# A change to a kernel

A Trainium2 kernel in raw Bass. Each change is traced through the code before it is run; then its result is given, and at the end why.

## The inputs

From the reference program:

~~~python
D_MODEL = 1024
BATCH = 1
SEQ = 1024
DEPTH = 1
N_META = 16
DN_HEAD_DIM = 128
DN_HEADS = D_MODEL // DN_HEAD_DIM
DN_KEY_DIM = DN_HEADS * DN_HEAD_DIM
DN_VAL_DIM = DN_HEADS * DN_HEAD_DIM
QKV_DIM = 2 * DN_KEY_DIM + DN_VAL_DIM
DN_CONV = 4
CHUNK = 64
LEAD_PAD = (-N_META) % CHUNK
POOL_GROUPS = 4
POOL_WINDOWS = (2, 4, 8, 16)
POOL_GROUP_DIM = D_MODEL // 8
POOL_WIDTH = POOL_GROUPS * POOL_GROUP_DIM
POOL_OUT_GROUP = D_MODEL // POOL_GROUPS
N_BRANCHES = 2
SPLIT_SIZES = (QKV_DIM, DN_VAL_DIM, DN_HEADS, DN_HEADS, POOL_WIDTH, N_BRANCHES * D_MODEL)
IN_DIM = QKV_DIM + DN_VAL_DIM + 2 * DN_HEADS + POOL_WIDTH + N_BRANCHES * D_MODEL
D_FF = 256 * ((8 * D_MODEL // 3 + 255) // 256)
FFN_CONV = 3
NORM_EPS = 1e-6
kernel_name = 'hybrid_gdn_pool_meta_block'
_drawn_inputs = setup_inputs
def setup_inputs(seed: int = 0) -> dict:
    key = jax.random.key(seed)
    ks = jax.random.split(key, 16)
    f32 = jnp.float32
    def normal(k, shape, scale):
        return jax.random.normal(k, shape, f32) * scale
    x = normal(ks[0], (BATCH, SEQ, D_MODEL), 1.0)
    meta_tokens = normal(ks[1], (N_META, D_MODEL), 1.0)
    norm_mix = 1.0 + normal(ks[2], (DEPTH, D_MODEL), 0.02)
    w_in = normal(ks[3], (DEPTH, D_MODEL, IN_DIM), D_MODEL ** -0.5)
    conv_qkv = normal(ks[4], (DEPTH, DN_CONV, QKV_DIM), DN_CONV ** -0.5)
    a_log = jnp.log(jax.random.uniform(ks[5], (DEPTH, DN_HEADS), f32, 1.0, 16.0))
    dt = jnp.exp(jax.random.uniform(ks[6], (DEPTH, DN_HEADS), f32, math.log(1e-3), math.log(1e-1)))
    dt_bias = dt + jnp.log(-jnp.expm1(-dt))
    head_norm = 1.0 + normal(ks[7], (DEPTH, DN_HEAD_DIM), 0.02)
    w_pool = normal(ks[8], (DEPTH, POOL_GROUPS, POOL_GROUP_DIM, POOL_OUT_GROUP), POOL_GROUP_DIM ** -0.5)
    pool_scale = 1.0 + normal(ks[9], (DEPTH, D_MODEL), 0.02)
    w_out = normal(ks[10], (DEPTH, D_MODEL, D_MODEL), D_MODEL ** -0.5)
    norm_ffn = 1.0 + normal(ks[11], (DEPTH, D_MODEL), 0.02)
    w_up = normal(ks[12], (DEPTH, D_MODEL, 2 * D_FF), D_MODEL ** -0.5)
    conv_ffn = normal(ks[13], (DEPTH, FFN_CONV, 2 * D_FF), FFN_CONV ** -0.5)
    w_down = normal(ks[14], (DEPTH, D_FF, D_MODEL), D_FF ** -0.5)
    norm_final = 1.0 + normal(ks[15], (D_MODEL,), 0.02)
    return {'x': x, 'meta_tokens': meta_tokens, 'norm_mix': norm_mix, 'w_in': w_in,
            'conv_qkv': conv_qkv, 'a_log': a_log, 'dt_bias': dt_bias, 'head_norm': head_norm,
            'w_pool': w_pool, 'pool_scale': pool_scale, 'w_out': w_out, 'norm_ffn': norm_ffn,
            'w_up': w_up, 'conv_ffn': conv_ffn, 'w_down': w_down, 'norm_final': norm_final}
def setup_inputs(seed=0):
    import zlib
    import numpy as np
    out = dict(_drawn_inputs(seed))
    spreads = {}
    factors = {'norm_mix': 3.842,
     'head_norm': 27.535,
     'pool_scale': 22.164,
     'norm_ffn': 15.14,
     'norm_final': 8.173}
    for name, (base, spread) in spreads.items():
        noise = np.random.default_rng([zlib.crc32(name.encode()), seed]).standard_normal(out[name].shape)
        drawn = base * np.exp(spread * noise) if base else spread * noise
        out[name] = __import__('jax').numpy.asarray(drawn.astype(out[name].dtype))
    for name, factor in factors.items():
        out[name] = (out[name] * factor).astype(out[name].dtype)
    return out
~~~

## The kernel

This version passes the check below. Parts that the changes do not touch are left out, as marked.

~~~python
from contextlib import ExitStack
import numpy as np
import concourse.bass as bass
from concourse import mybir
F32 = mybir.dt.float32
F32R = mybir.dt.float32r
ACT = mybir.ActivationFunctionType
ALU = mybir.AluOpType
AX_X = mybir.AxisListType.X
P = 128
D = 1024
SEQ = 1024
META = 16
KT = D // P
T = META + SEQ
HEADS = 8
CH = 128
# ... lines 18 to 23 left out
QKV_TILES = 3 * HEADS
# ... lines 25 to 35 left out
BLOCKS = [(0, 346), (346, 346), (692, T - 692)]
OBLOCKS = [(i * (TO // 3), TO // 3) for i in range(3)]
SUB = 16
BLKS = CH // SUB
# ... lines 40 to 46 stand in the diff
W_POOL = W_QKV + QKV_TILES
W_WPOOL = W_POOL + 4
W_ZG = W_WPOOL + 1
W_OUT = W_ZG + 3 * HEADS
# ... lines 51 to 54 left out
SLOTS = 3
# ... lines 56 to 64 left out
R_CONV, R_PSC, R_HN, R_CF = 0, 96, 104, 105
def constants():
    c = np.zeros((P, C_ALL), np.float32)
    r = np.arange(P)
# ... lines 69 to 78 stand in the diff
    return c
REC = ["P1", "V", "O", "SU", "OT"]
STEPS = ["P1", "TKN", "V", "TKB", "GROW", "KK", "TQ", "TKG", "O", "SU", "QK", "TQD", "OT"]
DOUBLING = []
for _n in range(len(LEVELS)):
    DOUBLING += [f"X{_n}", f"Y{_n}"]
STEPS += DOUBLING
LAST_Y = DOUBLING[-1]
TOP_X = DOUBLING[-2]
HALF = CH // 2
SQ = CH // 4
assert LEVELS == [SQ // 2, SQ, HALF] and SQ == 32
PREP_STEPS = [s for s in STEPS if s not in REC and s not in DOUBLING]
FORM = {"TKN": ("kn", 0), "TKB": ("kb", 1), "TQ": ("qn", 0), "TKG": ("kg", 1), "TQD": ("qd", 0)}
# ... lines 93 to 99 stand in the diff
assert [s for s in FIRST_PLAN if isinstance(s, str)] == PREP_STEPS
OUT_PLAN = [("unit", n, b) for b in range(3) for n in range(3)]
OUT_PLAN += [("unit", n, b) for n in (3, 4) for b in range(3)]
OUT_PLAN += [("unit", n, 0) for n in (5, 6, 7)]
OUT_PLAN += [("unit", 5, 1), ("back", 0), ("unit", 6, 1), ("forth", 0), ("back", 1)]
for _j, _unit in enumerate([("unit", 7, 1), ("unit", 5, 2), ("unit", 6, 2), ("unit", 7, 2), ("up", 0, 0),
# ... lines 106 to 122 left out
def hybrid_block(nc, x, meta_tokens, norm_mix, w_in, conv_qkv, a_log, dt_bias, head_norm, w_pool,
                 pool_scale, w_out, norm_ffn, w_up, conv_ffn, w_down, norm_final, consts, out):
    with ExitStack() as ctx:
        def sem(name):
            return ctx.enter_context(nc.semaphore(name))
# ... lines 128 to 143 left out
        cst = at("cst", [P, C_ALL], F32)
# ... lines 145 to 156 left out
        def plan(items, start=region):
            made, offset = [], start
            for name, shape, dt in items:
                size = 4 * int(np.prod(shape[1:]))
                made.append(at(name, shape, dt, offset))
                offset += size + (-size % 32)
            end[0] = offset
            return made
# ... lines 165 to 170 left out
            ("gtok", [P, NCH * HEADS], F32), ("gtmp", [P, 3, NCH * HEADS], F32)], end[0])
        after_gtmp = end[0]
        p_hi, p_lo, ybs = plan([
            ("p_hi", [P, 4, T], F32R), ("p_lo", [P, 4, T], F32R), ("ybs", [P, 2, TO], F32)], after_gtmp)
# ... lines 175 to 192 stand in the diff
            + [("ht", [P, KT, TO], F32)])
        yz, yg, yo = (yz0, yz1), (yg0, yg1), (yo0, yo1)
        h2, h2m = plan([("h2", [P, KT, D], F32), ("h2m", [HALO, D], F32)])
        after_h2 = end[0]
        xg, xv, cg, cv, sg = plan([
# ... lines 198 to 206 left out
        db = ctx.enter_context(nc.psum_tensor("db", [P, 4, 512], F32))
        mb = ctx.enter_context(nc.psum_tensor("mb", [P, 512], F32))
        qkv_d = nc.dram_tensor("qkv_d", [NCH * P, QKV_TILES * P], F32, kind="Internal").ap()
# ... lines 210 to 221 stand in the diff
            return f.unsqueeze(2).broadcast_to([P, n, P])
        def factor(kind, c):
            return fac[:, kind, bass.ds(c, 1), :].rearrange("p o h -> p (o h)")
        def first(n):
            return isinstance(n, int) and n == 0
        s_const = sem("s_const")
        s_zero = sem("s_zero")
# ... lines 229 to 260 left out
        s_spill = sem("s_spill")
# ... lines 262 to 273 left out
        s_ps = {n: sem(f"s_ps_{n}") for n in STEPS}
        s_ev = {n: sem(f"s_ev_{n}") for n in STEPS}
        s_bst = sem("s_bst")
        s_blk = sem("s_blk")
        s_sol = sem("s_sol")
        s_sst = sem("s_sst")
# ... lines 280 to 285 stand in the diff
        s_on = sem("s_on")
        s_ot = sem("s_ot")
        s_za = sem("s_za")
# ... lines 289 to 324 left out
        def heads(m, h):
            return m[:, h * HEADS // 2:(h + 1) * HEADS // 2, :]
        def dbank(name, h):
            return db[:, 2 * (STEPS.index(name) % 2) + h, :].rearrange("p (m c) -> p m c", m=HEADS // 2)
        def side(m):
            return slice(m % 2 * HALF, m % 2 * HALF + HALF)
        def tbank(b, n):
            return db[:, b, :].rearrange("p (k c) -> p k c", k=4)[:, :, 0:n]
        block = ctx.enter_context(nc.Block())
        @block.sync
        def _(sp):
            def load_w(n, src, i=0, per=3, wide=False):
                if n >= SLOTS:
                    sp.wait_ge(s_wlo, n - SLOTS + 1 + per * i)
                dst = w_raw[:, n % SLOTS, :]
                if not wide:
                    dst = dst.rearrange("p (k c) -> p k c", k=KT)
                sp.dma_start(dst, src).then_inc(s_w[n % SLOTS], 16)
# ... lines 343 to 345 left out
            sp.dma_start(gmix[0:META, :], norm_mix.broadcast_to([META, D])).then_inc(s_gmix, 16)
            sp.dma_start(xt[:, 1, :], x[0, 0:P, :]).then_inc(s_x[1], 16)
            sp.dma_start(gmix[META:, :], norm_mix.broadcast_to([P - META, D])).then_inc(s_gmix, 16)
            sp.dma_start(cst[:, C_ID:C_ID + P], consts[:, C_ID:C_ID + P]).then_inc(s_const, 16)
# ... lines 350 to 356 left out
            sp.dma_start(cst[:, P:], consts[:, P:]).then_inc(s_const, 16)
# ... lines 358 to 360 left out
            load_w(W_QKV + QKV_TILES - 1, cols(w_in, (QKV_TILES - 1) * P))
            for q, g in enumerate(GROUPS):
                load_w(W_POOL + q, cols(w_in, POOL_COL + g * P))
            sp.wait_ge(s_wlo, W_WPOOL - SLOTS + 1)
            sp.dma_start(w_raw[:, W_WPOOL % SLOTS, :].rearrange("p (g d) -> p g d", g=4),
                         w_pool[0].rearrange("g p d -> p g d")).then_inc(s_w[W_WPOOL % SLOTS], 16)
# ... lines 367 to 396 stand in the diff
            sp.dma_start(yl[:, :], yb_d[0:P, :]).then_inc(s_yl, 16)
            sp.wait_ge(s_form["qd"], 1)
            sp.wait_ge(s_vb, 1)
            load_tk(1)
            with sp.Fori(0, HEADS - 1) as i:
# ... lines 402 to 408 left out
                sp.dma_start(yl[:, :], yb_d[bass.ds(P + P * i, P), :]).then_inc(s_yl, 16)
# ... lines 410 to 412 left out
            def load_y(b, src, dst):
                o, w = OBLOCKS[b]
                sp.dma_start(dst[b % 2][:, :, :], src[:, o:o + w].rearrange("(k p) t -> p k t", p=P)
                             ).then_inc((s_ygin if dst is yg else s_yin)[b % 2], 16)
# ... lines 417 to 421 left out
            sp.wait_ge(s_ev["QK"], 2 * NCH)
            sp.wait_ge(s_ps["TQD"], 2 * NCH)
# ... lines 424 to 426 left out
            sp.wait_ge(s_ps[LAST_Y], 2 * (NCH - 1))
# ... lines 428 to 430 left out
            sp.wait_ge(s_ps["O"], 2 * NCH)
# ... lines 432 to 441 left out
            sp.dma_start(gffn[:, :], norm_ffn.broadcast_to([P, D])).then_inc(s_gffn, 16)
# ... lines 443 to 470 left out
        def _(pool):
            pool.memset(tiny[:, :], 0.0)
            pool.drain()
            pool.memset(eps_t, EPS).then_inc(s_zero, 1)
            pool.memset(prow[:, :, :], 0.0)
            pool.memset(ab_beta[:, :], 0.0)
            pool.memset(ab_g[:, :], 0.0).then_inc(s_zero, 1)
            pool.wait_ge(s_zero, 2)
# ... lines 479 to 481 left out
            def rows(v):
                return v.rearrange("o (i p) -> (o i) p", p=P)
            cf = conv_ffn.rearrange("o j (i p) -> (o j i) p", p=P)
            for dst, src in ((prow[0:R_PSC, 0, :], conv_qkv.rearrange("o j (i p) -> (o j i) p", p=P)),
# ... lines 486 to 488 left out
                pool.dma_start(dst, src).then_inc(s_prow, 16)
            def w_low(n, i=0, per=3):
                pool.wait_ge(s_whi, n + 1 + per * i)
                pool.tensor_tensor(w_lo[:, n % SLOTS, :], w_raw[:, n % SLOTS, :],
                                   w_hi[:, n % SLOTS, :].bitcast(F32), ALU.subtract).then_inc(s_wlo, 1)
# ... lines 494 to 497 left out
            pool.memset(pb[:, 0:16], 0.0).then_inc(s_zero, 1)
# ... lines 499 to 508 left out
            def mask(c):
                pool.tensor_tensor(nmx[:, :, :], per_head(factor(GCUM, c)),
                                   over_heads(cst[:, C_NEG:C_NEG + P]), ALU.add).then_inc(s_nm, 1)
            def state_parts(c):
                pool.tensor_tensor(kd[:, :, :], tk[:, HEADS:2 * HEADS, :], per_head(factor(FKD, c)),
# ... lines 514 to 528 stand in the diff
                    pool.tensor_tensor(out, low[:, j, j + 1:].unsqueeze(2).broadcast_to([n, rest, j + 1]),
                                       inv[:, j, 0:j + 1].unsqueeze(1).broadcast_to([n, rest, j + 1]), ALU.mult)
                    pool.drain()
                    t = pool.tensor_tensor(inv[:, j + 1:, 0:j + 1], inv[:, j + 1:, 0:j + 1], out, ALU.subtract)
                    if j < SUB - 2:
# ... lines 534 to 544 stand in the diff
            pool.wait_ge(s_yb[1], 16 * 4)
            pool.memset(gs[:, 0:1], 0.0).then_inc(s_yg, 16)
            pool.wait_ge(s_tk, 16)
            state_parts(0)
            for h in range(2):
                pool.memset(heads(st, h), 0.0).then_inc(s_ev["SU"], 1)
            with pool.Fori(0, HEADS) as i:
                pool.wait_ge(s_ev[LAST_Y], 2 * i + 2)
                mask(i + 1)
                substitute(i + 1)
                pool.wait_ge(s_ps["SU"], 2 * i + 2)
                pool.wait_ge(s_ps["OT"], 2 * i + 2)
# ... lines 557 to 570 left out
        def _(pe):
# ... lines 572 to 591 left out
            pe.wait_ge(s_const, 16)
# ... lines 593 to 635 left out
            for g in range(4):
                project(W_POOL + g, U_POOL + 3 * g)
                if g == 0:
                    turn(QKV_TILES - 1)
                    pe.wait_ge(s_const, 32)
# ... lines 641 to 652 left out
            def project_pool(q):
# ... lines 654 to 656 left out
                ws = slice(g * 2 * P + (j % 2) * P, g * 2 * P + (j % 2 + 1) * P)
                w1, w2 = (v[:, W_WPOOL % SLOTS, ws] for v in (w_hi, w_lo))
                for b, (o, w) in enumerate(OBLOCKS):
                    pe.wait_ge(s_gfree, U_WPOOL - 3 + 3 * j + b + 1)
                    u1, u2 = (v[:, g, OFF + o:OFF + o + w] for v in (p_hi, p_lo))
# ... lines 662 to 677 stand in the diff
                def product(a, b):
                    return lambda o, m: pe.matmul(o, a[:, m, :], b[:, m, :], start=True, stop=True)
                done = {n: (s_ev[n], 2 * (c - 1) if n in DOUBLING and n != LAST_Y else 2 * c) for n in STEPS}
                if name in FORM:
# ... lines 682 to 684 left out
                elif name == "GROW":
                    pe.wait_ge(s_gcp, c + 1)
                    each([], lambda o, m: pe.transpose(o, gcur[:, m:m + 1].broadcast_to([P, P]), ident))
                elif name == "KK":
                    each([done["TKN"], done["TKB"]], product(knt, kbt))
# ... lines 690 to 724 stand in the diff
                        pe.matmul(o, qdt[:, m, :], st[:, m, :], start=True, stop=False)
                        return pe.matmul(o, qkm[:, m, :], vv[:, m, :], start=False, stop=True)
                    each([done["V"], done["QK"], done["TQD"]], both)
                elif name == "SU":
# ... lines 729 to 735 left out
            pe.wait_ge(s_tm, QKV_TILES)
# ... lines 737 to 742 left out
            pe.wait_ge(s_ev["QK"], 2)
            pe.wait_ge(s_ev["TQD"], 2)
# ... lines 745 to 758 left out
            with pe.Fori(0, HEADS) as i:
                for k, name in enumerate(STEPS):
                    held = same_banks(name, STEPS[:k])
                    c = i if name in REC else i + 1
                    if not held:
                        freed = (LAST_Y, 2 * i)
                    elif held[-1] in REC:
                        freed = (held[-1], 2 * i + 2 if held[-1] == "SU" else 2 * i)
                    else:
                        freed = (held[-1], 2 * i if held[-1] in DOUBLING else 2 * i + 2)
# ... lines 769 to 861 left out
        def _(act):
# ... lines 863 to 988 left out
            for g, group in enumerate(GROUPS):
                act.wait_ge(s_g, 3 * (W_POOL + g))
                w_high(W_POOL + g + 2)
                for b, (o, w) in enumerate(BLOCKS):
# ... lines 993 to 995 left out
                    act.activation(px[:, 16 + o:16 + o + w], gb[:, b, 0:w], ACT.Copy).then_inc(s_gfree, 1)
# ... lines 997 to 1001 left out
                act.activation(p_hi[:, group, :], pool_out(group)[:, 16:], ACT.Copy).then_inc(s_phi, 1)
# ... lines 1003 to 1018 left out
            def copy_halves(name, dst, c):
                for h in range(2):
                    act.wait_ge(s_ps[name], 2 * c + h + 1)
                    act.activation(heads(dst, h), dbank(name, h), ACT.Copy).then_inc(s_ev[name], 1)
            def act_step(name, c):
# ... lines 1024 to 1027 left out
                elif name == "TQD":
                    copy_halves(name, qdt, c)
                elif name == "TKG":
                    copy_halves(name, kgt, c)
                elif name == "GROW":
# ... lines 1033 to 1038 stand in the diff
                    for h in range(2):
                        act.wait_ge(s_ps[name], 2 * c + h + 1)
                        act.activation(heads(ots, h), dbank(name, h), ACT.Square).then_inc(s_osq, 1)
                        act.activation(heads(orx, h), dbank(name, h), ACT.Copy).then_inc(s_ev[name], 1)
# ... lines 1043 to 1045 left out
                elif name == "OT":
                    copy_halves(name, ots, c)
                    act.wait_ge(s_ev[name], 2 * c + 2)
                    act.dma_start(ot_d[:, bass.ds(c * P, P)].rearrange("(h d) t -> d h t", d=P),
                                  ots[:, :, :]).then_inc(s_ot, 16)
            act.wait_ge(s_spill, 16 * QKV_TILES)
# ... lines 1052 to 1056 left out
            def gates(u, i):
                t, b = divmod(u, 3)
                o, w = OBLOCKS[b]
                if t == 0:
                    act.wait_ge(s_z, 3 * i + b + 1)
                    act.activation(zs[:, o:o + w], gb[:, b, 0:w], ACT.Sigmoid).then_inc(s_zsig, 1)
                else:
                    if t == 1:
                        act.wait_ge(s_yg, 16 * i + 16)
                    elif b == 0:
                        act.wait_ge(s_zg, i + 1)
                        act.dma_start(za_d[bass.ds(i * P, P), :], zs[:, :]).then_inc(s_za, 16)
                    act.wait_ge(s_g, U_ZG + 6 * i + 3 * (t - 1) + b + 1)
                    act.activation(gs[:, o:o + w], gb[:, b, 0:w], ACT.Sigmoid).then_inc(s_gfree, 1)
                if b == 2:
                    w_high(W_ZG + 3 + t, i)
                if u == 8:
                    act.wait_ge(s_gg, i + 1)
                    act.dma_start(yg_d[bass.ds(i * P, P), :], gs[:, :]).then_inc(s_yg, 16)
# ... lines 1076 to 1084 left out
            def y_high(b):
                o, w = OBLOCKS[b]
                for hf in range(2):
                    ks = slice(4 * hf, 4 * hf + 4)
                    act.wait_ge(s_y1, 2 * b + hf + 1)
                    act.activation(u_hi[:, ks, o:o + w], yo[b % 2][:, ks, :], ACT.Copy).then_inc(s_yhi, 1)
            def high2(j):
                n, c0 = (HALO, 0) if j == 0 else (P, HALO + (j - 1) * P)
                for h in range(2):
                    act.wait_ge(s_hnt, 2 * j + h + 1)
                    act.activation(u_hi[:, 4 * h:4 * h + 4, c0:c0 + n], tbank(2 + h, n), ACT.Copy).then_inc(s_u2hi, 1)
# ... lines 1096 to 1123 left out
            def take(j, before, i=0):
                dst = xg if j % 2 == 0 else xv
# ... lines 1126 to 1180 left out
        def _(dve):
            def drain():
                dve.drain()
# ... lines 1184 to 1192 left out
            for j in range(KT + 1):
# ... lines 1194 to 1196 left out
                for h in range(2):
                    dve.wait_ge(s_uhi, 2 * j + h + 1)
                    dst = slice(4 * h, 4 * h + 4), slice(c0, c0 + n)
# ... lines 1200 to 1237 left out
            def cumulate():
# ... lines 1239 to 1243 left out
                drain()
                dve.tensor_tensor(gtmp[:, 0, :], mb[:, 360:360 + NCH * HEADS], gflat(GCUM), ALU.subtract).then_inc(s_gsb, 1)
            def factors():
                dve.wait_ge(s_exp, 1)
                dve.reciprocal(ssq[:, 0:2 * HEADS, :], ssq[:, 0:2 * HEADS, :])
                drain()
# ... lines 1250 to 1257 left out
                drain()
                dve.tensor_tensor(fac[:, FQD], fac[:, FQ], eg, ALU.mult)
                dve.tensor_tensor(fac[:, FKG], fac[:, FKB], eg, ALU.mult).then_inc(s_fac, 1)
                drain()
            def scaled(f, n, src, kind, c):
                dve.tensor_tensor(form[:, n], tk[:, src * HEADS:(src + 1) * HEADS, :], per_head(factor(kind, c)),
                                  ALU.mult).then_inc(s_form[f], 1)
# ... lines 1265 to 1269 left out
            for q, g in enumerate(GROUPS):
# ... lines 1271 to 1273 left out
                src = px
                for k in range(g + 1):
                    dst = (pa, pb)[k % 2]
                    dve.tensor_tensor(dst[:, 16:], src[:, 16:], src[:, 16 - 2 ** k:16 + T - 2 ** k], ALU.add)
                    drain()
                    src = dst
                dst = pool_out(g)
                dve.tensor_scalar(dst[:, 16:], src[:, 16:], 1.0 / WINDOWS[g], None, ALU.mult)
                drain()
                dve.tensor_tensor(dst[:, 16:32], dst[:, 16:32], cst[:, C_INV + 16 * g:C_INV + 16 * g + 16], ALU.mult)
                drain()
                dve.tensor_tensor(dst[:, 16:], dst[:, 16:], px[:, 16:], ALU.subtract).then_inc(s_pw, 1)
                dve.wait_ge(s_phi, q + 1)
                dve.tensor_tensor(p_lo[:, g, :], dst[:, 16:], p_hi[:, g, :].bitcast(F32),
                                  ALU.subtract).then_inc(s_plo, 1)
                drain()
# ... lines 1290 to 1293 left out
                elif q == 2:
                    forms_first(0)
            def halves(name, turns, op, out_sem):
# ... lines 1297 to 1304 stand in the diff
                elif name == "TKB":
                    halves(name, c, lambda h: dve.tensor_copy(heads(kbt, h), dbank(name, h)), s_ev[name])
                elif name == "GROW":
                    dve.wait_ge(s_nm, c + 1)
                    halves(name, c, lambda h: dve.tensor_tensor(heads(ex, h), dbank(name, h), heads(nmx, h),
                                                                ALU.subtract), s_ev[name])
                elif name == "KK":
                    for h in range(2):
                        dve.wait_ge(s_dec, 2 * c + h + 1)
                        dve.wait_ge(s_ps[name], 2 * c + h + 1)
                        dve.tensor_tensor(heads(at_m, h), dbank(name, h), heads(ex, h), ALU.mult).then_inc(s_ev[name], 1)
                    scaled("qn", 0, 0, FQ, c)
                    scaled("kg", 1, 1, FKG, c)
                elif name == "TQ":
                    dve.wait_ge(s_ps[name], 2 * c + 2)
                    scaled("qd", 0, 0, FQD, c)
# ... lines 1321 to 1326 stand in the diff
                        for m in range(2):
                            t = dve.tensor_copy(heads(nmx, h)[HALF:, m::2, 0:HALF],
                                                dbank(name, h)[side(m), m::2, 0:HALF])
                        t.then_inc(s_ev[name], 1)
                elif name == LAST_Y:
                    for h in range(2):
                        dve.wait_ge(s_ps[name], 2 * (c - 1) + h + 1)
# ... lines 1334 to 1367 stand in the diff
                    halves(name, c, lambda h: dve.tensor_tensor(heads(orx, h), heads(vb, h), dbank(name, h),
                                                                ALU.subtract), s_ev[name])
                elif name == "O":
                    dve.wait_ge(s_ps[name], 2 * c + 2)
                    dve.tensor_tensor(st[:, :, :], st[:, :, :], per_head(factor(EGT, c)), ALU.mult)
                    dve.wait_ge(s_osq, 2 * c + 2)
                    dve.tensor_reduce(oss, ots[:, :, :], AX_X, ALU.add).then_inc(s_oss, 1)
                elif name == "SU":
                    drain()
# ... lines 1377 to 1380 left out
            def output_scale(c):
                dve.wait_ge(s_ort, c + 1)
                dve.reciprocal(orr, orr)
                drain()
                dve.wait_ge(s_ev["O"], 2 * c + 2)
                dve.tensor_tensor(orx[:, :, :], orx[:, :, :], per_head(orr), ALU.mult).then_inc(s_on, 1)
            for name in PREP_STEPS:
# ... lines 1388 to 1394 stand in the diff
                if t == 0:
                    dve.wait_ge(s_zsig, 3 * i + b + 1)
                    dve.scalar_tensor_tensor(zs[:, o:o + w], zs[:, o:o + w], gain(R_HN, 1), gb[:, b, 0:w],
                                             ALU.mult, ALU.mult).then_inc(s_zfree, 1)
                elif u == 5:
                    dve.wait_ge(s_gfree, U_ZG + 6 * i + 3)
                    dve.tensor_tensor(zs[:, :], zs[:, :], gs[:, :], ALU.mult).then_inc(s_zg, 1)
                elif u == 8:
                    dve.wait_ge(s_gfree, U_ZG + 6 * i + 6)
                    dve.wait_ge(s_yl, 16 * i + 16)
                    dve.tensor_tensor(gs[:, :], gs[:, :], yl[:, :], ALU.mult).then_inc(s_gg, 1)
            dve.wait_ge(s_ev["SU"], 2)
# ... lines 1407 to 1421 left out
            dve.tensor_reduce(oss, ots[:, :, :], AX_X, ALU.add).then_inc(s_oss, 1)
            output_scale(NCH - 1)
            def y_low(b):
# ... lines 1425 to 1429 left out
                drain()
                for ks in FEATURE_HALVES:
                    dve.tensor_tensor(yo[s][:, ks, :], yo[s][:, ks, :], yg[s][:, ks, :], ALU.add).then_inc(s_y1, 1)
                for hf, ks in enumerate(FEATURE_HALVES):
                    dve.wait_ge(s_yhi, 2 * b + hf + 1)
                    dve.tensor_tensor(u_lo[:, ks, o:o + w], yo[s][:, ks, :], u_hi[:, ks, o:o + w].bitcast(F32),
                                      ALU.subtract).then_inc(s_y, 1)
            for b in range(len(OBLOCKS)):
                y_low(b)
            def residual(j):
                n = HALO if j == 0 else P
                for h in range(2):
                    dst = h2m[:, h * 512:(h + 1) * 512] if j == 0 else h2[:, j - 1, h * 512:(h + 1) * 512]
                    dve.wait_ge(s_h2x[j // 3], 32 if j < 3 else 16)
                    dve.wait_ge(s_h2T, 2 * j + h + 1)
                    dve.tensor_tensor(dst, dst, db[0:n, h, :], ALU.add).then_inc(s_h2, 1)
            def scale2(j):
# ... lines 1447 to 1449 left out
                drain()
                dve.scalar_tensor_tensor(hx[0:n, j % 2, :], h2m[:, :] if j == 0 else h2[:, j - 1, :], nss[0:n, j:j + 1],
                                         gffn[0:n, :], ALU.mult, ALU.mult).then_inc(s_hx, 1)
            dve.wait_ge(s_gffn, 16)
            def low2(j):
                n, c0 = (HALO, 0) if j == 0 else (P, HALO + (j - 1) * P)
                for h in range(2):
                    dve.wait_ge(s_u2hi, 2 * j + h + 1)
                    dst = slice(4 * h, 4 * h + 4), slice(c0, c0 + n)
# ... lines 1459 to 1505 left out
            def add_down(i, u0, u1):
                for u in range(u0, u1):
                    t, half = divmod(u, 2)
                    dve.wait_ge(s_dn, 16 * i + u + 1)
                    dst = h2[:, t, half * 512:(half + 1) * 512]
# ... lines 1511 to 1562 left out
~~~

## The check

Each version is built for the chip and then run in the instruction-level simulator with its race detector on. The run must end, and the outputs must be finite and agree with the reference within bounds. A version can fail by a data race, a semaphore race, a deadlock, NaN or inf, wrong values, a read of memory that it has not written, or a refusal by the build. The simulator fills memory that was never written with NaN and refuses most reads of bytes that still belong to an earlier tile.

## Change 1, to the kernel above

~~~diff
--- before.py
+++ after.py
@@ -40,7 +40,7 @@
 LEVELS = [16, 32, 64]
 C_ID, C_CUM, C_NEG = 0, P, 2 * P
 C_LV = 3 * P
-C_INV = C_LV + len(LEVELS) * P
+C_INV = C_LV + 32
 C_ALL = C_INV + 4 * 16
 W_AB = 0
 W_QKV = 1
@@ -69,10 +69,7 @@
     c[:, C_ID:C_ID + P] = np.eye(P)
     c[:, C_CUM:C_CUM + P] = r[:, None] <= r[None, :]
     c[:, C_NEG:C_NEG + P] = np.where(r[:, None] > r[None, :], -NEG, 0.0)
-    def level(z):
-        return ((r[:, None] // z % 2 == 1) & (r[None, :] // z == r[:, None] // z - 1)).astype(np.float32)
-    for n, z in enumerate(LEVELS):
-        c[:, C_LV + n * P:C_LV + (n + 1) * P] = level(z)
+    c[:, C_LV:C_LV + SQ] = (r[:, None] // SUB % 2 == 1) & (r[None, :SQ] // SUB == 0)
     for g, w in enumerate(WINDOWS):
         c[:, C_INV + g * 16:C_INV + g * 16 + w] = np.float32(w) / np.arange(1, w + 1, dtype=np.float32)
         c[:, C_INV + g * 16 + w:C_INV + (g + 1) * 16] = 1.0
@@ -93,7 +90,7 @@
 PIECES = [(0, 3), (3, 6), (6, 8)]
 FEATURE_HALVES = slice(0, KT // 2), slice(KT // 2, KT)
 FILLS = {"P1": 2, "TKN": 0, "V": 1, "TKB": 0, "GROW": 1, "KK": 2, "TQ": 2, "TKG": 2, "O": 2, "SU": 2, "QK": 1,
-         "TQD": 1, "OT": 5, "X0": 1, "Y0": 2, "X1": 1, "Y1": 1, "X2": 0, "Y2": 1}
+         "TQD": 1, "OT": 2, "X0": 1, "Y0": 2, "X1": 2, "Y1": 2, "X2": 1, "Y2": 1}
 assert sum(FILLS.values()) == 9 * len(PIECES) and FILLS["P1"] < len(PIECES)
 FIRST_PLAN = ["TKN", ("pool", 0), "TKB", ("pool", 1), "GROW", ("pool", 2), ("pool", 3), "KK", ("pool", 4), "TQ",
               ("pool", 5), ("pool", 6), ("pool", 7), "TKG", "QK", "TQD"]
@@ -175,18 +172,20 @@
         xt, xs, gmix, prow = plan([
             ("xt", [P, 3, D], F32), ("xs", [P, 2, D], F32), ("gmix", [P, D], F32), ("prow", [P, 3, P], F32)],
             after_gtmp)
-        names = ["knt", "qnt", "kbt", "nmx", "ex", "at_m", "bd"]
+        names = ["knt", "qnt", "kbt", "nmx", "ex", "at_m"]
         live = ["qdt", "kgt", "kd", "vb", "qkm", "rr", "vv", "st", "ots"]
-        (tk, form, knt, qnt, kbt, nmx, ex, at_m, bd, blk, sol, upd, zs, gs, yl, qdt, kgt, kd, vb, qkm, rr, vv,
-         st, ots) = plan(
+        (tk, form, knt, qnt, kbt, nmx, ex, at_m, bds, rrs, tth, blk, sol, upd, zs, gs, yl, qdt, kgt, kd, vb, qkm, rr,
+         vv, st, ots) = plan(
             [("tk", [P, QKV_TILES, P], F32), ("form", [P, 2, HEADS, P], F32)]
             + [(n, [P, HEADS, P], F32) for n in names]
+            + [("bds", [P, HEADS, SQ], F32), ("rrs", [P, HEADS, SQ], F32), ("tth", [HALF, HEADS, HALF], F32)]
             + [("blk", [BLKS * HEADS, SUB * SUB], F32), ("sol", [BLKS * HEADS, SUB * SUB], F32),
                ("upd", [BLKS * HEADS, SUB * SUB // 4], F32),
                ("zs", [P, TO], F32), ("gs", [P, TO], F32), ("yl", [P, TO], F32)]
             + [(n, [P, HEADS, P], F32) for n in live])
         orx = vb
-        tt_m = kbt
+        xms = nmx[:, :, HALF:HALF + SQ]
+        tts = nmx[:, :, HALF + SQ:P]
         bw = OBLOCKS[0][1]
         yz0, yo0, yg0, yz1, yg1, yo1, ht = plan(
             [(n, [P, KT, bw], F32) for n in ("yz0", "yo0", "yg0", "yz1", "yg1", "yo1")]
@@ -210,12 +209,12 @@
         yb_d = nc.dram_tensor("yb_d", [D, TO], F32, kind="Internal").ap()
         za_d = nc.dram_tensor("za_d", [D, TO], F32, kind="Internal").ap()
         yg_d = nc.dram_tensor("yg_d", [D, TO], F32, kind="Internal").ap()
-        blk_d = nc.dram_tensor("blk_d", [BLKS * HEADS, SUB * SUB], F32, kind="Internal").ap()
-        sol_d = nc.dram_tensor("sol_d", [BLKS * HEADS, SUB * SUB], F32, kind="Internal").ap()
+        blk_d = nc.dram_tensor("blk_d", [HEADS * P, SQ], F32, kind="Internal").ap()
+        sol_d = nc.dram_tensor("sol_d", [HEADS * P, SQ], F32, kind="Internal").ap()
         ot_d = nc.dram_tensor("ot_d", [D, PAD + T], F32, kind="Internal").ap()
         ident = cst[:, C_ID:C_ID + P]
-        def lvl(n):
-            return cst[:, C_LV + n * P:C_LV + (n + 1) * P]
+        def square(p):
+            return slice(SQ * p, SQ * (p + 1))
         def over_heads(m, n=HEADS):
             return m.unsqueeze(1).broadcast_to([P, n, P])
         def per_head(f, n=HEADS):
@@ -280,6 +279,8 @@
         s_bd = sem("s_bd")
         s_rr = sem("s_rr")
         s_tt = sem("s_tt")
+        s_rd = sem("s_rd")
+        s_sz = sem("s_sz")
         s_osq = sem("s_osq")
         s_oss = sem("s_oss")
         s_ort = sem("s_ort")
@@ -367,30 +368,34 @@
             def load_tk(c):
                 sp.dma_start(tk[:, :, :].rearrange("p t d -> p (t d)"),
                              qkv_d[bass.ds(c * P, P), :]).then_inc(s_tk, 16)
-            def invert(c, n=BLKS):
-                def block(b, m):
-                    return m[SUB * b:SUB * (b + 1), :, SUB * b:SUB * (b + 1)]
-                def rows(m, b):
-                    return m[HEADS * b:HEADS * (b + 1), :].rearrange("h (r c) -> r h c", r=SUB)
-                stored = 16 * c * BLKS if n < BLKS else 16 + 16 * BLKS * (c - 1)
+            def by_rows(m):
+                return m.rearrange("(h p) c -> p h c", h=HEADS)
+            def sub_blocks(m, e):
+                return m.rearrange("(g e r) (f c) -> e f g r c", e=2, r=SUB, f=2)[e][e]
+            def sub_rows(m, e):
+                n = BLKS * HEADS // 2
+                return m[e * n:(e + 1) * n, :].rearrange("g (r c) -> g r c", r=SUB)
+            def invert(c):
                 sp.wait_ge(s_ev["KK"], 2 * c + 2)
-                for b in range(n):
-                    sp.dma_start(rows(blk_d, b), block(BLKS - n + b, at_m)).then_inc(s_bst, 16)
-                sp.wait_ge(s_bst, stored + 16 * n)
-                sp.dma_start(blk[0:HEADS * n, :], blk_d[0:HEADS * n, :]).then_inc(s_blk, 16)
+                for p in range(P // SQ):
+                    sp.dma_start(by_rows(blk_d)[square(p)], at_m[square(p), :, square(p)]).then_inc(s_bst, 16)
+                sp.wait_ge(s_bst, 16 * (P // SQ) * (c + 1))
+                for e in range(2):
+                    sp.dma_start(sub_rows(blk, e), sub_blocks(blk_d, e)).then_inc(s_blk, 16)
                 sp.wait_ge(s_sol, c + 1)
-                sp.dma_start(sol_d[0:HEADS * n, :], sol[0:HEADS * n, :]).then_inc(s_sst, 16)
-                sp.wait_ge(s_sst, 16 * c + 16)
-                if n < BLKS:
-                    sp.wait_ge(s_zero, 4)
-                for b in range(n):
-                    sp.dma_start(block(BLKS - n + b, bd), rows(sol_d, b)).then_inc(s_bd, 16)
+                for e in range(2):
+                    sp.dma_start(sub_blocks(sol_d, e), sub_rows(sol, e)).then_inc(s_sst, 16)
+                sp.wait_ge(s_sst, 32 * c + 32)
+                sp.dma_start(bds[:, :, :], by_rows(sol_d)).then_inc(s_bd, 16)
             for j, c0 in enumerate((Z_COL, GA_COL, GB_COL)):
                 load_w(W_ZG + j, cols(w_in, c0))
             sp.wait_ge(s_spill, 16 * QKV_TILES)
             sp.wait_ge(s_conv, QKV_TILES)
             load_tk(0)
-            invert(0, 1)
+            sp.wait_ge(s_zero, 4)
+            sp.dma_start(by_rows(sol_d), bds[:, :, :]).then_inc(s_sz, 16)
+            sp.wait_ge(s_sz, 16)
+            invert(0)
             sp.wait_ge(s_gfree, U_ZG)
             sp.wait_ge(s_yb[0], 16 * 4)
             sp.wait_ge(s_yb[1], 16 * 4)
@@ -514,15 +519,15 @@
                                    ALU.mult).then_inc(s_kd, 1)
                 pool.tensor_tensor(vb[:, :, :], tk[:, 2 * HEADS:, :], per_head(factor(FV, c)),
                                    ALU.mult).then_inc(s_vb, 1)
-            def substitute(c, n=BLKS):
-                n *= HEADS
+            def substitute(c):
+                n = BLKS * HEADS
                 low = blk[0:n, :].rearrange("p (r c) -> p r c", c=SUB)
                 inv = sol[0:n, :].rearrange("p (r c) -> p r c", c=SUB)
                 pool.memset(sol[0:n, :], 0.0)
                 pool.drain()
                 pool.memset(sol[0:n, ::SUB + 1], 1.0)
                 pool.drain()
-                pool.wait_ge(s_blk, 16 * c + 16)
+                pool.wait_ge(s_blk, 32 * c + 32)
                 for j in range(SUB - 1):
                     rest = SUB - 1 - j
                     out = upd[0:n, 0:rest * (j + 1)].rearrange("p (r c) -> p r c", c=j + 1)
@@ -534,11 +539,14 @@
                         pool.drain()
                 t.then_inc(s_sol, 1)
             pool.wait_ge(s_plo, 4)
+            pool.wait_ge(s_spill, 16 * QKV_TILES)
+            pool.memset(bds[:, :, :], 0.0).then_inc(s_zero, 1)
             mask(0)
-            pool.memset(bd[:, :, :], 0.0).then_inc(s_zero, 1)
+            pool.memset(rr[:, :, :], 0.0)
+            pool.memset(tth[:, :, :], 0.0).then_inc(s_zero, 1)
             w_low(W_ZG)
             w_low(W_ZG + 1)
-            substitute(0, 1)
+            substitute(0)
             w_low(W_ZG + 2)
             pool.wait_ge(s_gfree, U_ZG)
             pool.wait_ge(s_yb[0], 16 * 4)
@@ -662,16 +670,30 @@
                     for m, (wt, u) in enumerate(((w1, u1), (w1, u2), (w2, u1))):
                         mm = pe.matmul(gb[:, b, 0:w], wt, u, start=(m == 0), stop=(m == 2))
                     mm.then_inc(s_g, 1)
+            def settled():
+                pe.wait_ge(s_const, 32)
             def step(name, c, freed):
                 bank = 2 * (STEPS.index(name) % 2)
-                def each(inputs, op):
+                def each(inputs, op, tiles=False):
                     for h in range(2):
+                        if tiles:
+                            settled()
                         if freed:
                             pe.wait_ge(s_ev[freed[0]], freed[1] + h + 1)
                         for s, v in inputs:
                             pe.wait_ge(s, v + h + 1)
                         for m in range(4):
                             t = op(db[:, bank + h, m * P:(m + 1) * P], 4 * h + m)
+                        t.then_inc(s_ps[name], 1)
+                def squares(inputs, op):
+                    for h in range(2):
+                        settled()
+                        if freed:
+                            pe.wait_ge(s_ev[freed[0]], freed[1] + h + 1)
+                        for s, v in inputs:
+                            pe.wait_ge(s, v + h + 1)
+                        for m in range(4 * h, 4 * h + 4):
+                            t = op(db[:, bank, m * SQ:(m + 1) * SQ], m)
                         t.then_inc(s_ps[name], 1)
                 def turned(src):
                     return lambda o, m: pe.transpose(o, src[:, m, :], ident)
@@ -690,35 +712,51 @@
                 elif name == "QK":
                     each([done["TQ"]], product(knt, qnt))
                 elif name == "X0":
-                    pe.wait_ge(s_bd, 16 + 16 * BLKS * c)
-                    each([done["KK"]], product(at_m, bd))
-                elif name == "Y0":
+                    settled()
                     pe.wait_ge(s_rr, c)
-                    each([done["X0"]], product(nmx, rr))
-                elif name == "X1":
-                    def left_squares(o, m):
-                        for z in (0, HALF):
-                            t = pe.matmul(o[z + SQ:z + HALF, 0:SQ], at_m[:, m, z + SQ:z + HALF], tt_m[:, m, z:z + SQ],
+                    def lower(o, m):
+                        for p in range(P // SQ):
+                            t = pe.matmul(o[square(p), :], at_m[square(p), m, square(p)], bds[square(p), m, :],
                                           start=True, stop=True)
                         return t
-                    each([(s_tt, 2 * (c - 1))], left_squares)
+                    squares([done["KK"]], lower)
+                elif name == "Y0":
+                    def upper(o, m):
+                        for p in range(P // SQ):
+                            t = pe.matmul(o[square(p), :], xms[square(p), m, :], rrs[square(p), m, :],
+                                          start=True, stop=True)
+                        return t
+                    squares([done["X0"]], upper)
+                elif name == "X1":
+                    settled()
+                    pe.wait_ge(s_tt, c)
+                    def left_squares(o, m):
+                        for p in (0, 2):
+                            t = pe.matmul(o[square(p + 1), :], at_m[square(p), m, square(p + 1)], tts[square(p), m, :],
+                                          start=True, stop=True)
+                        return t
+                    squares([], left_squares)
                 elif name == "Y1":
                     def right_squares(o, m):
-                        for z in (0, HALF):
-                            pe.matmul(o[z:z + SQ, 0:SQ], nmx[:, m, z:z + SQ], rr[:, m, z + SQ:z + HALF],
+                        for p in (0, 2):
+                            pe.matmul(o[square(p), :], xms[square(p + 1), m, :], rrs[square(p + 1), m, :],
                                       start=True, stop=True)
-                        return pe.matmul(o[SQ:HALF, 0:SQ], rr[:, m, SQ:HALF], nmx[:, m, 0:SQ], start=True, stop=True)
-                    each([done["X1"], done["Y0"]], right_squares)
+                        return pe.matmul(o[square(1), :], rrs[square(1), m, :], xms[square(1), m, :],
+                                         start=True, stop=True)
+                    squares([done["X1"], done["Y0"]], right_squares)
                 elif name == TOP_X:
+                    settled()
+                    pe.wait_ge(s_rd, c + 1)
                     each([done["Y1"]], lambda o, m: pe.matmul(
-                        o[side(m), 0:HALF], at_m[:, m, HALF:], tt_m[:, m, 0:HALF], start=True, stop=True))
+                        o[side(m), 0:HALF], at_m[0:HALF, m, HALF:], tth[:, m, :], start=True, stop=True), True)
                 elif name == LAST_Y:
                     each([done[TOP_X]], lambda o, m: pe.matmul(
-                        o[side(m), 0:HALF], nmx[:, m, 0:HALF], rr[:, m, HALF:], start=True, stop=True))
+                        o[side(m), 0:HALF], nmx[HALF:, m, 0:HALF], rr[HALF:, m, HALF:], start=True, stop=True), True)
                 elif name == "P1":
                     pe.wait_ge(s_ev["SU"], 2 * c + 2)
                     each([done["TKG"]], product(kgt, st))
                 elif name == "V":
+                    pe.wait_ge(s_rd, c + 1)
                     each([done["P1"], done[LAST_Y]], product(rr, orx))
                 elif name == "O":
                     def both(o, m):
@@ -1033,6 +1071,14 @@
                     for h in range(2):
                         act.wait_ge(s_ev[name], 2 * c + h + 1)
                         act.activation(heads(ex, h), heads(ex, h), ACT.Exp).then_inc(s_dec, 1)
+                elif name == "Y0":
+                    act.wait_ge(s_ps["V"], 2 * c)
+                    act.wait_ge(s_tt, c)
+                    for p in range(2):
+                        act.activation(tth[square(p), :, square(p)], tts[square(p), :, :], ACT.Copy)
+                    for p in range(P // SQ):
+                        t = act.activation(rr[square(p), :, square(p)], rrs[square(p), :, :], ACT.Copy)
+                    t.then_inc(s_rd, 1)
                 elif name == "V":
                     copy_halves(name, vv, c)
                 elif name == "O":
@@ -1297,8 +1343,8 @@
                 for h in range(2):
                     dve.wait_ge(s_ps[name], 2 * turns + h + 1)
                     op(h).then_inc(out_sem, 1)
-            def turned_squares(dst, src):
-                return dve.transpose(dst.rearrange("p m c -> p (m c)"), src.rearrange("p m c -> p (m c)"))
+            def dsquares(name):
+                return db[:, 2 * (STEPS.index(name) % 2), 0:HEADS * SQ].rearrange("p (m c) -> p m c", m=HEADS)
             def dve_step(name, c):
                 if name == "TKN":
                     dve.wait_ge(s_ps[name], 2 * c + 2)
@@ -1321,6 +1367,31 @@
                 elif name == "QK":
                     halves(name, c, lambda h: dve.tensor_tensor(heads(qkm, h), dbank(name, h), heads(ex, h),
                                                                 ALU.mult), s_ev[name])
+                elif name == "X0":
+                    dve.wait_ge(s_bd, 16 * c + 16)
+                    dve.wait_ge(s_rd, c)
+                    dve.transpose(rrs[:, :, :], bds[:, :, :]).then_inc(s_rr, 1)
+                    dve.wait_ge(s_ps[name], 2 * c)
+                    dve.tensor_tensor(xms, dsquares(name), cst[:, C_LV:C_LV + SQ].unsqueeze(1).broadcast_to(
+                        [P, HEADS, SQ]), ALU.mult).then_inc(s_ev[name], 2)
+                elif name == "Y0":
+                    dve.wait_ge(s_ps[name], 2 * c)
+                    dve.tensor_tensor(rrs[:, :, :], rrs[:, :, :], dsquares(name), ALU.subtract).then_inc(s_ev[name], 2)
+                    drain()
+                    dve.transpose(tts, rrs[:, :, :]).then_inc(s_tt, 1)
+                elif name == "X1":
+                    dve.wait_ge(s_ps[name], 2 * c)
+                    for p in (1, 3):
+                        t = dve.tensor_copy(xms[square(p), :, :], dsquares(name)[square(p), :, :])
+                    t.then_inc(s_ev[name], 2)
+                elif name == "Y1":
+                    dve.wait_ge(s_rd, c + 1)
+                    dve.wait_ge(s_ps[name], 2 * c)
+                    dve.tensor_scalar(tth[square(1), :, square(0)], dsquares(name)[square(1), :, :], -1.0, None, ALU.mult)
+                    for p in (0, 2):
+                        t = dve.tensor_scalar(rr[square(p), :, square(p + 1)], dsquares(name)[square(p), :, :], -1.0, None,
+                                              ALU.mult)
+                    t.then_inc(s_ev[name], 2)
                 elif name == TOP_X:
                     for h in range(2):
                         dve.wait_ge(s_ps[name], 2 * (c - 1) + h + 1)
@@ -1334,34 +1405,6 @@
                         for m in range(2):
                             t = dve.tensor_scalar(heads(rr, h)[0:HALF, m::2, HALF:],
                                                   dbank(name, h)[side(m), m::2, 0:HALF], -1.0, None, ALU.mult)
-                        t.then_inc(s_ev[name], 1)
-                elif name == "X0":
-                    dve.wait_ge(s_bd, 16 + 16 * BLKS * c)
-                    dve.wait_ge(s_ps["V"], 2 * c)
-                    turned_squares(rr, bd).then_inc(s_rr, 1)
-                    halves(name, c - 1, lambda h: dve.tensor_tensor(
-                        heads(nmx, h), dbank(name, h), over_heads(lvl(0), HEADS // 2), ALU.mult), s_ev[name])
-                elif name == "Y0":
-                    for h in range(2):
-                        dve.wait_ge(s_ps[name], 2 * (c - 1) + h + 1)
-                        dve.tensor_tensor(heads(rr, h), heads(rr, h), dbank(name, h), ALU.subtract).then_inc(s_ev[name], 1)
-                        drain()
-                        turned_squares(heads(tt_m, h), heads(rr, h)).then_inc(s_tt, 1)
-                elif name == "X1":
-                    for h in range(2):
-                        dve.wait_ge(s_ps[name], 2 * (c - 1) + h + 1)
-                        for z in (0, HALF):
-                            t = dve.tensor_copy(heads(nmx, h)[z + SQ:z + HALF, :, z:z + SQ],
-                                                dbank(name, h)[z + SQ:z + HALF, :, 0:SQ])
-                        t.then_inc(s_ev[name], 1)
-                elif name == "Y1":
-                    for h in range(2):
-                        dve.wait_ge(s_ps[name], 2 * (c - 1) + h + 1)
-                        dve.tensor_scalar(heads(tt_m, h)[SQ:HALF, :, 0:SQ], dbank(name, h)[SQ:HALF, :, 0:SQ], -1.0, None,
-                                          ALU.mult)
-                        for z in (0, HALF):
-                            t = dve.tensor_scalar(heads(rr, h)[z:z + SQ, :, z + SQ:z + HALF],
-                                                  dbank(name, h)[z:z + SQ, :, 0:SQ], -1.0, None, ALU.mult)
                         t.then_inc(s_ev[name], 1)
                 elif name == "P1":
                     dve.wait_ge(s_vb, c + 1)
@@ -1388,7 +1431,11 @@
                 if name != "TQD":
                     dve_step(name, 0)
             dve.wait_ge(s_bd, 16)
-            turned_squares(rr, bd).then_inc(s_ev[LAST_Y], 2)
+            dve.wait_ge(s_zero, 5)
+            for p in range(P // SQ):
+                t = dve.transpose(rr[square(p), :, square(p)], bds[square(p), :, :])
+            t.then_inc(s_ev[LAST_Y], 2)
+            dve.drain().then_inc(s_rd, 1)
             def gated(u, i):
                 t, b = divmod(u, 3)
                 o, w = OBLOCKS[b]
~~~

### Trace

1. The diff, in order.
- Constants: `C_LV` shrinks to one [P, 32] mask.
- `FILLS` is redistributed.
- Plan: `bd` goes and `bds`, `rrs`, `tth` come; `xms` and `tts` are views of `nmx`.
- DRAM: `blk_d` and `sol_d` become [1024, 32].
- Semaphores: `s_rd` and `s_sz` are new.
- SP: `invert` is rewritten, and `sol_d` is first filled with zeros.
- Pool: full `substitute(0)`, plus memsets of `bds`, `rr` and `tth`.
- PE: `squares` for X0 to Y1, K=64 operands for X2 and Y2, and an `s_rd` wait before V.
- ACT: Y0 copies. DVE: X0 to Y1 rewritten, with four transposes for chunk 0.

2. Constants and fills. The mask keeps rows whose 16-block is odd and columns 0 to 15, which is the old level 0 inside one 32-square. The new fills are P1 2, V 1, GROW 1, KK 2, TQ 2, TKG 2, O 2, SU 2, QK 1, TQD 1, OT 2, X0 1, Y0 2, X1 2, Y1 2, X2 1, Y2 1. They sum to 27 = 9*3, so the assert holds.

3. Offsets. `tk` takes 12288 bytes and `form` 8192, ending at 20480. Six names of 4096 end at 45056. `bds` 1024, `rrs` 1024 and `tth` 8*64*4 = 2048 end at 49152, exactly where `bd` ended. `blk`, `sol`, `upd` end at 51456. With TO near 1026, the three rows `zs`, `gs`, `yl` end near 63840. Then `qdt` 63840, `kgt` 67936, `kd` 72032, `vb` 76128, `qkm` 80224, `rr` 84320 to 88416. The live buffers end near 100704. Counted from the start of the region, no later buffer moves.

4. `invert`. In `(g e r) (f c)`, 32*2*16 = 1024 rows and 2*16 = 32 columns; `[e][e]` takes 32 diagonal blocks [32, 16, 16], matching 32 rows of `blk`. Counts: `s_bst` 64 at c=0, 320 at c=4, 576 at c=8; `s_blk` and `s_sst` 32, 160, 288; `s_bd` 16, 80, 144. Each wait takes the full sum of its group. Off-diagonal parts of `sol_d` hold zeros from `bds`, ordered by `s_zero` 4 and `s_sz` 16.

5. Can `sol_d`, `sol` or `bds` be rewritten too early? The pool's `substitute(i + 1)` follows `s_ev[LAST_Y]` 2i+2. That follows DVE's `s_bd` wait and PE's X0 reads for that chunk. SP then waits for `s_sol`. Closed.

6. Does the arithmetic hold? `at_m` holds A transposed. X0 gives A·D inside each square, and Y0 subtracts (D·A·D) transposed from `rrs`; `tts` is its transpose. X1 gives A[p+1,p]·T_p, and Y1 gives the negated upper piece for `rr` and, from square 1, the lower piece for `tth`. X2 reads `at_m[0:HALF, m, HALF:]` with `tth`; Y2 reads rows 64 up of `nmx` and `rr`. All contractions have equal start partitions. The zeros in `rr` and `tth` come from the new memsets.

7. Semaphores of the chain. X0(c) sets `s_rr` to c and `s_ev["X0"]` to 2c; PE waits 2c-1 and 2c. `s_tt` reaches c. `s_rd` is 1 from the DVE drain, then c+1 from ACT. Can ACT's first increment overtake the drain's? ACT waits `s_ps["V"]` 2, and V(0) waits `s_rd` 1. No.

8. PSUM. X0 is step 13, so bank 2; Y0 bank 0; X1 bank 2; Y1 bank 0. Several row tiles write one bank, but each quadrant keeps one row tile within a step. The Trainium skill's PSUM page reports errors for different row tiles on one bank and quadrant, while also quoting a stricter vendor rule for a whole bank. That leaves a small residual doubt. DVE reads only after both increments.

9. DVE hazards. `rrs` is transposed in X0 and read in Y0 after `s_ps["Y0"]`, which follows a later DVE increment. The subtract and the second transpose have a `drain()` between. The transposes take three-dimensional operands where they were flattened before; the builder's rule for that is not printed.

10. The startup memsets. The pool now runs `wait_ge(s_plo, 4)`, `wait_ge(s_spill, 16 * QKV_TILES)`, the `bds` memset, `mask(0)`, then `pool.memset(rr[:, :, :], 0.0)`. Earlier the first write of `rr` was DVE's transpose, after the prep steps. Who else owns bytes 84320 to 88416 at that moment? `p_hi`, `p_lo`, `ybs` are planned from `after_gtmp`, call it G: 4*1040*4 = 16640 each for the first two, then about 8224. `p_lo` spans G+16640 to G+33280, and `ybs` ends near G+41504.

11. Bounds on G. The declarations up to `gtok` are left out, so G is bracketed. `tk`, `at_m`, `blk` and `sol` are filled for chunk 0 while pool projections remain, so the passing code needs G at least 51456. Above, SBUF leaves about 208 KiB. Three sets of three 4096-byte weight slots take 36864 bytes, and `u_hi` with `u_lo` about 66600, so the region has roughly 107000 bytes and G is at most about 66000. For G from 51456 to 66000, `p_lo` ends between 84736 and 99280 and starts below 82640. It therefore overlaps `rr` throughout, by 416 bytes at the least. With G at 51456, `ybs` covers the rest of `rr`.

12. Is PE finished with `p_lo` then? `project_pool` reads `p_lo[:, g, ...]` as `u2`. `FIRST_PLAN` puts units 0 to 7 between TKN and TKG. `s_plo` 4 says only that DVE has written `p_lo`; `s_spill` concerns the QKV tiles. The waits that cover those reads, `s_gfree` at `U_ZG` and both `s_yb`, stand after `substitute(0)`, below the new memset. `mask(0)` adds no wait. The old DVE write of `rr` came after QK(0), which PE issues after all pool units. The new write has no such order.

13. Does `s_zero` 5 help? It orders DVE's later writes of `rr` after the memset, not the memset after PE's reads. `tth` at 47104 lies below 51456 and is unaffected.

14. Weighing. The inverse algebra, the DMA counts and the semaphores close. The early memset of `rr` lands on memory that the pool projections still read, with nothing ordering pool against PE. This is expected to be reported as a data race ahead of any wrong pooled value. Remaining doubt lies in the omitted start of the region and in the transpose operands.

Verdict before the run: it fails with a data race (chance of passing: 27 in 100).

### Result

The version failed with a data race.

~~~text
RaceCondition: Single-core race (core 0)
WRITE(rr_101) without proper synchronization with prior op READ(p_lo_73) which is PE instruction #2409, but this WRITE is only synchronized with PE instructions through #2399.
Prior Instruction I-1871 :  PE Matmult out=[dt.float32@gb_set:[[1536, 128], [1, 342]]] in=[dt.float32r@p_lo_73_set+3134:[[4160, 128], [1, 342]], dt.float32r@w_hi_52_set+2816:[[3072, 128], [1, 128]]] start_tensor_calc=False stop_tensor_calc=False tile_size=(128, 128) tile_position=(0, 0) 
Current Instruction I-520 :  PL Memset out=[dt.float32@rr_101_set:[[1024, 128], [1, 1024]]] mode=Const constant=0 
~~~

## Trying a fix

Step 12 found it: the prior op is PE's READ(p_lo_73), instruction #2409; Pool's WRITE(rr_101), I-520, is synchronized only through #2399. The `rr` memset must follow `s_gfree` at `U_ZG` and both `s_yb` waits, where `p_lo` and `ybs` are done, yet still precede `s_zero` 5.

~~~diff
--- before.py
+++ after.py
@@ -543,6 +543,5 @@
             pool.memset(bds[:, :, :], 0.0).then_inc(s_zero, 1)
             mask(0)
-            pool.memset(rr[:, :, :], 0.0)
-            pool.memset(tth[:, :, :], 0.0).then_inc(s_zero, 1)
+            pool.memset(tth[:, :, :], 0.0)
             w_low(W_ZG)
             w_low(W_ZG + 1)
@@ -552,4 +551,5 @@
             pool.wait_ge(s_yb[0], 16 * 4)
             pool.wait_ge(s_yb[1], 16 * 4)
+            pool.memset(rr[:, :, :], 0.0).then_inc(s_zero, 1)
             pool.memset(gs[:, 0:1], 0.0).then_inc(s_yg, 16)
             pool.wait_ge(s_tk, 16)
~~~

The three waits cover the pool projections and the stores from `ybs`. The fifth `s_zero` increment still arrives once, and DVE writes `rr` only after it. The new risk is a cycle: DVE now also needs `w_low(W_ZG + 2)` and the pool stores before chunk 0's transposes, and their producers are partly left out. They likely precede the main loop. A hidden fault in the three-dimensional transposes or in the row tiles is the larger doubt. Chance of passing: 77 in 100.

The patched version passed the check.

The pass bears out the new place of the `rr` memset and shows no cycle in the simulator; the forecast's "likely" for producers left out was a guess. The patch cures the fault with a real order, though whether both `s_yb` waits are needed depends on G of step 10, which left-out lines set: `ybs` starts at G+33280 and reaches `rr` only if G is below 55136. It gives up clearing `rr` while the projections run. The patched version was not run on a chip.

## Why change 1 failed

The deciding rule is that a write must be ordered after each earlier read of the bytes it takes, whichever name the reader used; the check's message names a pair without that order. A count from the producer of `p_lo` says nothing about its reader.

Before the change the order came through QK(0): DVE first wrote `rr` after the prep steps, where it waits on `s_ps["QK"]`, and PE issues QK(0) after all pool units.

A chip could be harmed too, depending on timing: the Trainium skill's architecture page calls unsynced access by independent engines a real hazard, and zeroed `p_lo` would drop part of the pooled product.

The trace in hindsight. The trace's verdict was right. Steps 10 to 12 decided it and hold.

Step 11 rested on left-out declarations, bracketing G between 51456 and about 66000. The message's element range needs G between 53776 and 59240, inside that bracket.

The patched version keeps the transposes of step 9 and the row tiles of step 8, so the build and simulator accept both; for the chip, step 8's doubt about the stricter whole-bank wording stays open. No second fault showed.

To carry over. When a change adds a write, or moves one earlier, in a buffer whose bytes an older buffer shares, list the last readers and writers of the older one and check that the new write is ordered after them, directly or through other engines; a wait on the older buffer's producer alone does not cover its readers.
